# A change to a kernel

A Trainium2 kernel in raw Bass. Each change is traced through the code before it is run; then its result is given, and at the end why.

## The inputs

From the reference program:

~~~python
D_MODEL = 1024
BATCH = 1
SEQ = 512
DEPTH = 2
HEAD_DIM = 64
N_GROUP_HEADS = 4
GROUP_WIDTH = N_GROUP_HEADS * HEAD_DIM
MIX_WIDTH = 4 * GROUP_WIDTH
MLA_Q_RANK = 256
MLA_KV_RANK = 128
MLA_NOPE = 64
MLA_ROPE = 32
MLA_V = 64
SWA_KV_HEADS = 2
SWA_WINDOW = 128
IDX_HEADS = 8
IDX_DIM = 32
DSA_TOPK = 256
FOX_HEADS = 4
D_FF = 4 * D_MODEL
ROPE_THETA = 10000.0
Q_BLOCK = 128
EPS = 1e-6
IN_SPLITS = (
    MLA_Q_RANK, MLA_KV_RANK, MLA_ROPE,
    GROUP_WIDTH, SWA_KV_HEADS * HEAD_DIM, SWA_KV_HEADS * HEAD_DIM,
    GROUP_WIDTH, GROUP_WIDTH, GROUP_WIDTH, IDX_HEADS * IDX_DIM, IDX_DIM, IDX_HEADS,
    GROUP_WIDTH, GROUP_WIDTH, GROUP_WIDTH, FOX_HEADS,
)
IN_WIDTH = sum(IN_SPLITS)
DEPTH_2 = 1
DN_HEADS = 8
DN_DK = 128
DN_DV = 128
DN_QK_WIDTH = DN_HEADS * DN_DK
DN_WIDTH = DN_HEADS * DN_DV
CONV_K = 4
CHUNK = 64
DIL_CONFIGS = ((128, 1), (512, 4), (2048, 16))
HEADS_PER_GROUP = 4
ATTN_HEADS = HEADS_PER_GROUP * len(DIL_CONFIGS)
ATTN_HEAD_DIM = 64
def setup_inputs(seed=0):
    out = dict(first_inputs(seed))
    for name, value in second_inputs(seed + 1).items():
        if name != "x":
            out[name + "_2"] = value
    return out
def setup_inputs(seed=0):
    import zlib
    import numpy as np
    out = dict(_drawn_inputs(seed))
    spreads = {}
    factors = {'mla_q_norm': 8.0,
     'mla_kv_norm': 5.834,
     'swa_sinks': 8.0,
     'fox_b_f': 2.816,
     'norm_w_2': 6.739,
     'ada_b_2': 7.878,
     'a_log_2': 2.984,
     'dn_norm_w_2': 8.0,
     'final_norm_w_2': 2.79}
    for name, (base, spread) in spreads.items():
        noise = np.random.default_rng([zlib.crc32(name.encode()), seed]).standard_normal(out[name].shape)
        drawn = base * np.exp(spread * noise) if base else spread * noise
        out[name] = __import__('jax').numpy.asarray(drawn.astype(out[name].dtype))
    for name, factor in factors.items():
        out[name] = (out[name] * factor).astype(out[name].dtype)
    return out
~~~

## The kernel

This version passes the check below. Parts that the changes do not touch are left out, as marked.

~~~python
import itertools
from contextlib import ExitStack, contextmanager
import numpy as np
import concourse.bass as bass
from concourse import mybir
F32 = mybir.dt.float32
F32R = mybir.dt.float32r
BF16 = mybir.dt.bfloat16
ACT = mybir.ActivationFunctionType
ALU = mybir.AluOpType
AX_X = mybir.AxisListType.X
P = 128
S = 512
D = 1024
T = S // P
KD = D // P
DEPTH = 2
# ... lines 18 to 31 left out
VALUES_W = V_MLA + 256
def tok(name):
    return PLACE[name]
QA, KA, BQ, BK, CQ, CK, QI, KI, DQ, DK = 0, 4, 8, 10, 12, 14, 16, 18, 19, 21
# ... lines 36 to 40 left out
SPLIT_RING = 3
SLOT = 1056
PAIR_SLOT = 1088
class Chain:
    def __init__(self, eng, sem):
        self.eng, self.sem, self.n = eng, sem, 0
# ... lines 47 to 51 left out
    for _ in range(n):
        pe.matmul(bank[:, 0:P], ident_half[:], ident_half[:], start=True, stop=True)
class WeightRing:
    def __init__(self, nc, ctx):
        self.buf = ctx.enter_context(nc.sbuf_tensor("weight_ring", [P, RING, SLOT], F32))
        self.pairs = ctx.enter_context(nc.sbuf_tensor("weight_pairs", [P, SPLIT_RING, 2, PAIR_SLOT], F32R))
        self.landed = [ctx.enter_context(nc.semaphore(f"weights_landed_{i}")) for i in range(RING)]
        self.rounded = ctx.enter_context(nc.semaphore("weights_rounded"))
        self.split = ctx.enter_context(nc.semaphore("weights_split"))
# ... lines 61 to 109 left out
    def sems(self):
# ... lines 111 to 116 left out
def stage(nc, names):
    with ExitStack() as ctx:
        sems = [ctx.enter_context(nc.semaphore(n)) for n in names.split()]
        yield sems
        clear(nc, sems)
class Part:
    def __init__(self, nc, ctx):
        self.nc, self.ctx, self.block, self.made = nc, ctx, None, []
    def sems(self, prefix, names):
# ... lines 126 to 144 left out
def spread(ap, axis, n):
    ap = ap.unsqueeze(axis)
    shape = list(ap.shape)
    shape[axis] = n
    return ap.broadcast_to(shape)
Q_NORM, KV_NORM, PER_LAYER = 0, 2, 4
def opening(nc, sb, psum, weights, x, operand, small, a):
    ident = sb("ident", [P, P])
# ... lines 153 to 155 left out
    ident_half = sb("ident_half", [P, P], BF16)
# ... lines 157 to 159 left out
    sinks = sb("sinks", [P, DEPTH, 4])
# ... lines 161 to 167 left out
    with ExitStack() as ctx:
        early = ctx.enter_context(nc.sbuf_tensor("early_root", [P, 1], F32))
        window = ctx.enter_context(nc.sbuf_tensor("window", [P, 2 * P], F32))
# ... lines 171 to 174 left out
        with stage(nc, TAIL_SEMS + " filled cleared masked formed gains_landed vectors_landed others_landed "
                   "vectors_turned stored halved x_landed_0 x_landed_1 x_landed_2 x_landed_3") as sems, nc.Block() as block:
            filled, cleared, masked, formed, gains_landed, vectors_landed, others_landed, vectors_turned, stored, halved = sems[-14:-4]
# ... lines 178 to 246 left out
            def _(act):
                act.wait_ge(filled, 2)
                act.activation(early[:], eps[:], ACT.Sqrt)
                for t in range(T):
                    act.wait_ge(x_landed[t], 16)
                    norm.square(act, t)
                    norm.root(act, t)
                for t in range(T - 1):
                    norm.high(act, t)
                weights.high(act, 1 - SPLIT_RING)
                norm.high(act, T - 1)
                act.wait_ge(stored, 1)
                act.activation(silu_c[:], cols[:, 8:16], ACT.Silu)
            @block.tensor
            def _(pe):
                pe.wait_ge(masked, 1)
                pe.wait_ge(halved, 1)
                keep_busy(pe, psum[:, 7, :], ident_half, 40)
                for t in range(T):
                    norm.turn(pe, t)
                    if t < T - 1:
                        keep_busy(pe, psum[:, 7, :], ident_half, 12)
                pe.wait_ge(norm.low_rows, 2)
                pe.wait_ge(gains_landed, 16 * 2 * DEPTH)
                n = DEPTH * PER_LAYER
                pe.transpose(psum[:, 0, 0:n], gain_rows[:], ident[0:n, 0:n]).then_inc(vectors_turned, 1)
                pe.wait_ge(vectors_landed, 16 * 5)
                pe.transpose(psum[:, 1, 0:64], vec_rows[:], ident[0:64, 0:64])
                pe.transpose(psum[:, 1, 64:160], conv_rows[:], ident[0:96, 0:96]).then_inc(vectors_turned, 1)
                pe.wait_ge(norm.low_rows, 4)
                keep_busy(pe, psum[:, 2, :], ident_half, 60)
            @block.gpsimd
            def _(pool):
                own = Chain(pool, masked)
                pool.wait_ge(filled, 1)
                own(pool.affine_select(out=ident[:], in_=ident[:], compare_op=ALU.not_equal, fill=1.0, base=0,
                                       pattern=[[-1, P]], channel_multiplier=1))
                pool.wait_ge(filled, 4)
                own(pool.affine_select(out=causal[:], in_=causal[:], compare_op=ALU.is_ge, fill=MASKED, base=S - P,
                                       pattern=[[-1, S]], channel_multiplier=1))
                own(pool.affine_select(out=window[:], in_=window[:], compare_op=ALU.is_ge, fill=MASKED, base=P,
                                       pattern=[[-1, 2 * P]], channel_multiplier=1))
                own(pool.affine_select(out=window[:], in_=window[:], compare_op=ALU.is_gt, fill=MASKED, base=0,
                                       pattern=[[1, 2 * P]], channel_multiplier=-1))
    return ((ident, ones, causal, (ident_half, causal_half, window_half), gate_forms, eps),
            (gains, sinks, forget_bias), (cols, conv_cols, head_vecs, gate_row, silu_c))
TAIL_SEMS = ("gain_landed tile_done summed gated squared totalled rooted renormed squared_again rooted_again scaled turned "
             "high_rows low_rows tail_own")
class Norm:
    def __init__(self, psum, x, weights, ident, eps, small, work, operand, sems, again=None, ident_half=None):
        self.ident_half = ident_half
        self.SLOTS, self.TURNS = work.shape[1] - 1, 2
        self.psum, self.x, self.weights, self.ident, self.eps = psum, x, weights, ident, eps
        self.rows, self.gain, self.operand = work[:, 0:self.SLOTS, :], work[:, self.SLOTS, :], operand
        self.halves = [small[:, 0:4], small[:, 4:8]]
        self.total, self.root_of, self.rstd = small[:, 8:12], small[:, 12:16], small[:, 16:20]
# ... lines 303 to 397 left out
class Residual(Norm):
    def products(self, pe, start, lhs, chunks, per_half, written=None, freed=None, between=None):
        psum, weights = self.psum, self.weights
# ... lines 401 to 407 left out
        psum, weights = self.psum, self.weights
# ... lines 409 to 438 left out
    def add(self, dve, c, t, end, gate=None):
# ... lines 440 to 447 left out
        if gate is not None:
            row, buf = gate
# ... lines 450 to 452 left out
            dve.tensor_tensor(buf[:, n % 2, :], prod, row[:, cols], ALU.mult).then_inc(self.gated, 1)
# ... lines 454 to 494 left out
        if self.operand is not None:
            weights.high(act, end - SPLIT_RING + 1)
            self.high(act, T - 1)
class Job:
    def __init__(self, scores, width, mask, scale, values, sink=None, sinks=None):
# ... lines 500 to 516 stand in the diff
    def _(pe):
        def scores(p):
            pair = (2 * p, 2 * p + 1)
            if freed is not None and p < len(freed[1]):
                pe.wait_ge(freed[0], freed[1][p])
            for j in pair:
                if j >= SB:
                    pe.wait_ge(powered, j - SB + 1)
            for i in range(len(jobs[2 * p].scores)):
                for j in pair:
                    lhs, rhs = jobs[j].scores[i]
                    pe.matmul(psum[:, j % SB, 0:jobs[j].width], lhs, rhs, start=(i == 0), stop=False)
            for j in pair:
                first = jobs[j].width - jobs[j].mask.shape[1]
                pe.matmul(psum[:, j % SB, first:jobs[j].width], ident_half[:], jobs[j].mask, start=False,
# ... lines 532 to 538 stand in the diff
                    elif split_copies:
                        pe.wait_ge(copied_act, p)
                    else:
                        pe.wait_ge(copied_act, j - 1)
                for b in range(jobs[j].width // P):
                    mm = pe.transpose(psum[:, TB + j % 2, b * P:(b + 1) * P],
                                      probs[:, j % PB, b * P:(b + 1) * P], ident[:])
                mm.then_inc(turned, 1)
        def values(p):
# ... lines 548 to 578 stand in the diff
                    pe.wait_ge(sem, count_needed)
            if 0 <= p - VALUES < pairs:
                values(p - VALUES)
            if p == TURN:
                for sem, count_needed in turns_ready:
                    pe.wait_ge(sem, count_needed)
            if 0 <= p - TURN < pairs:
# ... lines 586 to 593 stand in the diff
        def largest(j):
            dve.wait_ge(scored, j + 1)
            dve.tensor_reduce(stats[:, 4, j:j + 1], psum[:, j % SB, 0:jobs[j].width], AX_X, ALU.max).then_inc(found, 1)
        def shift(j):
            job = jobs[j]
            dve.wait_ge(found, j + 1)
            if job.sink is None:
                dve.tensor_scalar(stats[:, 0, j:j + 1], stats[:, 4, j:j + 1], -job.scale, None,
                                  ALU.mult).then_inc(shifted, 1)
# ... lines 603 to 615 stand in the diff
            dve.wait_ge(turned, j + 1)
# ... lines 617 to 637 stand in the diff
            dve.tensor_tensor(low, psum[:, OUT + run % 2, :], high.bitcast(F32), ALU.subtract).then_inc(stored_low, 1)
        count, step, needed, picked = besides or (0, None, 0, None)
        n_besides = 0
        def beside(p, times):
            nonlocal n_besides
            for _ in range(times):
# ... lines 644 to 650 left out
        for p in range(pairs + STORE + 1):
            if count and p == needed:
                assert n_besides == count
                dve.wait_ge(besides_done, count)
            if p < pairs:
                largest(2 * p)
# ... lines 657 to 678 stand in the diff
            act.wait_ge(shifted, j + 1)
            if j >= PB:
                act.wait_ge(turned, j - PB + 1)
            act.activation(probs[:, j % PB, 0:job.width], psum[:, j % SB, 0:job.width], ACT.Exp,
                           bias=stats[:, 0, j:j + 1], scale=job.scale,
                           accum_out=stats[:, 1, j:j + 1]).then_inc(powered, 1)
        def copy(j):
            w = jobs[j].width
            act.wait_ge(turned, j + 1)
            if j >= 2:
# ... lines 689 to 695 stand in the diff
            if 0 <= p - TURN < pairs:
                copy(2 * (p - TURN))
                if not split_copies:
                    copy(2 * (p - TURN) + 1)
# ... lines 700 to 712 stand in the diff
        w = weights.take(pe)
        for kk in range(w[0].shape[1]):
            if written is not None:
                pe.wait_ge(written, k + 1)
            for t in range(T):
                tile = slice(t * P, (t + 1) * P)
# ... lines 719 to 723 left out
def product_by_channels(pe, psum, banks, weights, pair, chunks, written=None):
# ... lines 725 to 728 left out
        for h, bank in enumerate(banks):
# ... lines 730 to 738 left out
def rows(w, k0, kk, c0, c1):
# ... lines 740 to 745 left out
class OutputProducts:
    def __init__(self, part, prefix, psum, x, weights, ident, ident_half, eps, small, work, lhs, per_half):
        self.per_half, self.weights, self.lhs, self.psum = per_half, weights, lhs, psum
        self.block = part.block
        self.tail = Residual(psum, x, weights, ident, eps, small, work, lhs, part.sems(prefix, TAIL_SEMS),
                             ident_half=ident_half)
        self.first = self.start = None
    def first_half(self, pe, stored_low, banks_freed):
        k, self.start = 0, self.weights.taken
        for i in range(self.per_half):
            w = self.weights.take(pe)
            for kk in range(w[0].shape[1]):
                if k == 0:
                    pe.wait_ge(*banks_freed)
                pe.wait_ge(stored_low, k + 1)
# ... lines 761 to 777 left out
        def _(sp):
            weights.send(sp, start + 1)
            sp.wait_ge(*rows_read)
            tail.load_gain(sp, gain_row)
            weights.send(sp, start + 2 * per_half - 1)
            tail.gain_loaded(sp)
        @self.block.tensor
        def _(pe):
            finish_woven(self.first)
            tail.second_half(pe, self.lhs, KD, per_half)
        @self.block.scalar
        def _(act):
            tail.finish_act(act, start, per_half)
        @self.block.vector
        def _(dve):
            tail.finish_dve(dve, start, per_half)
# ... lines 794 to 805 left out
def layers(nc, psum, x, operand, weights, consts, vectors, plans, small, besides_last, a):
    ident, ones, causal, (ident_half, causal_half, window), gate_forms, eps = consts
    all_gains, all_sinks, all_forget_bias = vectors
    table_rows = nc.inline_tensor(tables(), name="position_tables")
    for l, (_, n_out, n_down) in enumerate(plans):
        lay = ExitStack()
        def sb(name, shape, ctx=lay, dtype=F32):
            return ctx.enter_context(nc.sbuf_tensor(f"{name}_{l}", shape, dtype))
        gains = all_gains[:, l * PER_LAYER:(l + 1) * PER_LAYER]
        sinks = all_sinks[:, l, :]
        forget_bias = all_forget_bias[:, l:l + 1]
        last = l == DEPTH - 1
        with part(nc) as layer:
            with ExitStack() as mix:
                values = sb("values", [P, T, VALUES_W], mix)
# ... lines 821 to 827 left out
                with ExitStack() as ctx:
                    n_selected, held, scores_ready, turns_ready, values_ready, picked = front(
                        layer, f"front_{l}", psum, weights, operand, turned, values, sb("latents", [P, T, LATENT_W], ctx), gates,
                        chosen, gains, forget_bias[:, 0:1], gate_forms, small, ident, ident_half, causal,
                        sb("position_table", [P, TABLE_W], ctx)[:], table_rows,
                        sb("latent_t", [P, 3, 2, S], ctx, F32R)[:], sb("gate_work", [P, 3, S], ctx)[:], best, select)
                mixed = operand
                with ExitStack() as ctx:
                    jobs = layer_jobs(turned, values, gates, kept, causal_half, window, sinks)
# ... lines 837 to 847 stand in the diff
                              output.fill(stored_low, (powered, n_jobs)))
                output.rest((scored, n_jobs // 4), a["norm2"][l:l + 1, :])
            besides = besides_last() if last else (None, None)
            with ExitStack() as ctx:
                hidden = sb("hidden", [P, KH, 2, S], ctx, F32R)
                work = sb("mlp_work", [P, 3, D], ctx)
                mlp(layer, f"mlp_{l}", (output.tail.low_rows, 2 * T), psum, x, weights, operand, hidden, KH, work, n_down // 2,
# ... lines 855 to 857 left out
class Modulation:
    LAG, SLOTS = 2, 3
# ... lines 860 to 874 left out
    def add(self, dve):
        i = self.n_added
        if i < self.count:
            k, part = i // 3, i % 3
            row, total = self.buf[:, i % self.SLOTS, :], self.sums[:, part, :]
# ... lines 880 to 888 left out
class UpProjection:
    B = 3
    def __init__(self, psum, weights, turned_x, hidden, n, work, start, sems, summed=None):
        self.summed = summed
        self.psum, self.weights, self.turned_x, self.hidden, self.n, self.start = psum, weights, turned_x, hidden, n, start
        flat = work[:].rearrange("p r d -> p (r d)").rearrange("p (b s) -> p b s", s=S)
        self.relu, self.square = flat[:, 0:self.B], flat[:, self.B:2 * self.B]
        self.rectified, self.squared, self.rounded, self.low = sems
# ... lines 897 to 937 left out
def mlp(part, prefix, input_ready, psum, x, weights, operand, hidden, n, work, per_half, ident, ident_half, eps, small, gain_row,
        besides=(None, None)):
# ... lines 940 to 947 left out
    sems, block = part.sems(prefix, names), part.block
# ... lines 949 to 954 left out
        _, masks = besides[0]
# ... lines 956 to 961 left out
    def _(sp):
        for f in range(n):
            weights.send(sp, start + f + 1)
            if f == 0:
                sp.wait_ge(*input_ready)
            if modulation is not None:
                modulation.send(sp)
        weights.send(sp, second)
        if modulation is not None:
            sp.dma_start(gate_row[:], gate_source.to_broadcast([P, D])).then_inc(biases_landed, 16)
        for f in range(n):
            weights.send(sp, second + f + 1)
            if modulation is not None:
                modulation.send(sp)
        weights.send(sp, down + per_half // 2)
        sp.wait_ge(low, n)
        tail.load_gain(sp, gain_row)
        if modulation is not None:
            sp.wait_ge(modulation.added, modulation.count)
            for i, row in enumerate(bias_rows):
                sp.dma_start(biases[:, i, :], row.to_broadcast([P, D])).then_inc(biases_landed, 16)
        weights.send(sp, end - 1)
        tail.gain_loaded(sp)
    if masks is not None:
        @block.gpsimd
        def _(pool):
            pool.wait_ge(*input_ready)
            masks(pool, Chain(pool, masked))
# ... lines 990 to 1020 left out
    def _(pe):
        pe.wait_ge(*input_ready)
        up_1.products(pe)
        for c in range(2):
            pe.wait_ge(rectified_1, n - 4 + 4 * c)
            product_by_tokens(pe, psum, 4 * c, weights, hidden, per_half, n, low_1)
        up.products(pe)
        tail.products(pe, down, hidden, n, per_half, low, ((rectified, n - 4), (rectified, n)), rows_between)
    @block.scalar
    def _(act):
        up_1.rectify(act)
        for i in range(first_down, second):
            weights.high(act, i)
        up.rectify(act)
        tail.finish_act(act, down, per_half)
    @block.vector
    def _(dve):
        up_1.squares(dve, modulation)
        for c in range(2):
            for i in range(per_half):
                weights.low(dve, first_down + c * per_half + i)
            dve.wait_ge(weights.items_done, first_down + (c + 1) * per_half)
            for t in range(T):
                cols = slice(c * 512, (c + 1) * 512)
                dve.tensor_tensor(x[:, t, cols], psum[:, 4 * c + t, :], x[:, t, cols], ALU.add).then_inc(summed_1, 1)
        up.squares(dve, modulation)
        dve.wait_ge(summed_1, 2 * T)
        tail.finish_dve(dve, down, per_half, None, between)
# ... lines 1049 to 1051 left out
SWAPPED = (BK, BQ, BQ + 1, CQ, CQ + 1, CK, CK + 1)
PAIR_TILES = ((KI, BK), (QI, QI + 1), (BQ, BQ + 1), (CQ, CQ + 1), (CK, CK + 1), (DQ, DQ + 1), (DK, DK + 1))
PAIR_COLS = (("ki", "ki", "ki", "ki", "bk"), ("qi",), ("bq",), ("cq_",), ("ck_",), ("dq",), ("dk",))
TOKEN_COLS = dict(A=("cv", "w"), B=("cq", "ckv", "kr", "f"), C=("bv", "dv"))
LATENT_W = 420
FRONT = ([("pair", 0), ("pair", 1)] + [("tokens", "A")] + [("pair", 2), ("pair", 3), ("pair", 4)] + [("tokens", "B")]
         + [("pair", 5), ("pair", 6), ("ukv", None), ("uq", None), ("tokens", "C")])
TABLE_W = 4 * S + P
def tables():
# ... lines 1061 to 1064 left out
    found = np.zeros((P, TABLE_W), np.float32)
# ... lines 1066 to 1094 left out
def front(part, prefix, psum, weights, operand, turned, values, lat, gates, chosen, gains, forget_bias, gate_forms, small, ident, ident_half, causal,
# ... lines 1096 to 1109 left out
    n_ring = len(SWAPPED)
# ... lines 1111 to 1125 left out
    sems, block, held = part.sems(prefix, names), part.block, {}
# ... lines 1127 to 1129 left out
     kr_permuted, kr_sined, q_permuted, q_sined, pool_own, copied_bk) = sems
# ... lines 1131 to 1164 left out
    def _(pe):
# ... lines 1166 to 1170 left out
        def dense():
            for kind, which, i, last, slot, d in steps():
# ... lines 1173 to 1181 left out
                elif kind == "tokens":
# ... lines 1183 to 1185 left out
                    per, width = w[0].shape[1], w[0].shape[2]
# ... lines 1187 to 1348 left out
    def _(dve):
        own = Chain(dve, dve_own)
# ... lines 1351 to 1432 left out
        def turn_q():
            for s in range(2):
                for hh in range(2):
                    h = 2 * s + hh
                    dve.wait_ge(q_permuted, h + 1)
                    dve.wait_ge(roped_pool, n_ring + 1 + (1 if h == 3 else 0))
                    dve.tensor_tensor(q_tmp(h), psum[64:96, 2 * ((9 + s) % 2) + hh, :], sin_32[64:96],
                                      ALU.mult).then_inc(q_sined, 1)
# ... lines 1441 to 1444 left out
    def _(pool):
        own = Chain(pool, pool_own)
        own(pool.memset(turned[0:64, KA, :], 0.0))
        pool.wait_ge(table_landed, 16)
        for r, tile in enumerate(SWAPPED):
# ... lines 1450 to 1453 left out
            if tile == BK:
                own(pool.tensor_tensor(turned[64:128, BK + 1, :], x[64:128], other[64:128], ALU.add))
                pool.tensor_tensor(x[0:64], x[0:64], other[0:64], ALU.add).then_inc(roped_pool, 1)
            else:
                pool.tensor_tensor(x, x, other, ALU.add).then_inc(roped_pool, 1)
        pool.wait_ge(tokens_stored, 2 * T)
        pool.wait_ge(squared, 2 * T)
        pool.tensor_copy(spread_f.rearrange("p t (h c) -> p t h c", h=4),
                         spread(lat[:, :, LATENT_W - 4:LATENT_W], 3, 32)).then_inc(repeated, 1)
# ... lines 1463 to 1465 left out
        for h in (1, 2, 3):
            own(pool.tensor_tensor(keys_rope(h), keys_rope(0), q_tmp(KR_TMP), ALU.add))
        pool.tensor_tensor(keys_rope(0), keys_rope(0), q_tmp(KR_TMP), ALU.add).then_inc(roped_pool, 1)
        for h in range(4):
            pool.wait_ge(q_permuted, h + 1)
# ... lines 1471 to 1477 stand in the diff
def select_keys(chosen, kept, best):
    per_tile = 2 * TOP_K // 8 + 1
    def step(dve, i):
        t, i = 1 + i // per_tile, i % per_tile
        s = chosen[:, t - 1, 0:(t + 1) * P]
        if i == per_tile - 1:
# ... lines 1484 to 1488 left out
def layer_jobs(turned, values, gates, chosen, causal, window, sinks):
    jobs = []
    for group in JOB_ORDER:
        for pair in range(2):
# ... lines 1493 to 1536 left out
GROUPS = 3
# ... lines 1538 to 1563 left out
    before, sums_of_taps, squares, soft, sigmoids, scratch = work
# ... lines 1565 to 1586 left out
        def _(sp):
            sp.dma_start(x_kept[:], x[:]).then_inc(x_stored, 16)
            weights.send(sp, end)
            sp.wait_ge(x_stored, 16)
# ... lines 1591 to 1774 left out
        def _(pool):
            pool.wait_ge(x_stored, 16)
            for c in range(2 * H):
                if c < H:
                    pool.wait_ge(evicted, c + 1)
                    src = tokens(k_tok, c)
                else:
                    pool.wait_ge(activated, c + 1)
                    src = by_token(tiles[c])
                if c >= H + NSQ:
                    pool.wait_ge(turned, c - NSQ + 1)
                elif c >= NSQ:
                    pool.wait_ge(reduced, c - NSQ + 1)
                pool.tensor_tensor(by_token(squares[c % NSQ]), src, src, ALU.mult).then_inc(squared, 1)
def woven(order, held=None, **programs):
# ... lines 1790 to 1796 left out
    for _ in program:
# ... lines 1798 to 1813 left out
def delta(nc, psum, weights, turned_x, spilled, staging, q_t, k_t, k_tok, v_tok, decay_rows, beta_t, tok_cols, last_decay,
# ... lines 1815 to 1822 left out
    READ, OUT, ADDED, DENSE, SLOTS = 3, 4, 5, 6, 3
    start = weights.taken
    pairs = n_dense // 2
# ... lines 1826 to 2225 left out
def row_gate_products(part, psum, weights, pair, pair_ready, merged, gate_ready, bank_free):
    start = weights.taken
    end = start + KD
    times_done, = part.sems("rows", "times_done")
    block = part.block
    @block.sync
    def _(sp):
        weights.send(sp, end)
    @block.tensor
    def _(pe):
        pe.wait_ge(*pair_ready)
        for c in range(0, KD, 2):
            pe.wait_ge(*bank_free[c // 2])
            product_by_channels(pe, psum, ((c + 4) % 8, (c + 5) % 8), weights, pair, KD)
    @block.scalar
    def _(act):
        for c in range(KD):
            weights.high(act, start + c + 1)
    @block.vector
    def _(dve):
        for c in range(KD):
            weights.low(dve, start + c + 1)
            dve.wait_ge(weights.items_done, start + 2 * (c // 2) + 2)
            dve.wait_ge(gate_ready, c + 1)
            dve.tensor_tensor(merged[:, c, :], psum[:, (c + 4) % 8, :], merged[:, c, :], ALU.mult).then_inc(times_done, 1)
# ... lines 2251 to 2259 left out
def second_items(w_in, w_proj_a, w_proj_b, w_out):
    one = lambda w: w.rearrange("o r c -> (o r) c")
    win, wa, wb, wout = (one(w) for w in (w_in, w_proj_a, w_proj_b, w_out))
    KB = wb.shape[0] // P
# ... lines 2264 to 2271 left out
def second_part(nc, psum, x, turned_x, weights, consts, vectors, masks, plan, small, out, a):
    ident, ones, causal, (ident_half, causal_half, window), gate_forms, eps = consts
    cols, conv_cols, head_vecs, gate_row, silu_c = vectors
    decay_mask, level_masks, window_incl_half, residues_half = masks
    _, n_conv, n_out, KB = plan
    n_conv += weights.taken
    with ExitStack() as all2:
        def sb(name, shape, ctx=all2, dtype=F32):
            return ctx.enter_context(nc.sbuf_tensor(name, shape, dtype))
# ... lines 2281 to 2299 left out
                                    (sb("before", [P, 3, S + 3], c2), sb("tap_sums", [P, 2, S], c2), [b[:, i, :] for b in (sb("squares", [P, 2, S], c2),
                                      x[:, 3, :].rearrange("p (i s) -> p i s", i=2)) for i in range(2)],
                                     sb("soft", [H, 2, S], c2), sb("sigmoids", [2 * H, S], c2)[:],
                                     (x[0:H, 0, :].rearrange("p (a s) -> p a s", a=2), x[0:H, 2, 0:4 * T], x[0:H, 1, 0:S],
                                      x[0:H, 1, S:2 * S])), n_conv, (x, x_kept))
# ... lines 2305 to 2317 left out
        with ExitStack() as ctx:
            y_pair = sb("y_pair", [P, KD, 2, S], ctx, F32R)
            q = sb("q_dilated", [P, KB, S], ctx)
            stats = sb("stats_2", [P, 5, 2 * GROUPS * 2 * T], ctx)
            y = x[:].rearrange("p t d -> p (t d)").rearrange("p (c s) -> p c s", s=S)[:, 0:KB, :]
            k = k_t[:, 0:KB, :]
            v = q_t.rearrange("p c s -> p (c s)")[:, 0:T * KB * P].rearrange("p (t c) -> p t c", t=T)
            with part(nc) as merge:
                stored, v_stored, low, gate_ready = projected_and_gated(
                    merge, psum, weights, turned_x, v_tok, q_t, y_pair, merged, k_t.rearrange("p c s -> p (c s)"), spilled, cols,
                    ident, sb("o_stats", [P, 4, T * H], ctx), y, q, k, v, KB)
# ... lines 2329 to 2335 stand in the diff
                        merge, scores_done, powers_done, psum, weights, turned_x, q_t, k, spilled[2 * H:2 * H + KB], y, y_pair,
                        stats, sb("lse", [4, GROUPS, S], c2), sb("top", [4, 2, S], c2), sb("pair", [4, 2, P], c2), ident, KB)
                merged_and_last_products(
                    merge, gate_stored, banks_weighed, y_low, z_weighted, psum, weights, y_pair, KB, q_t, merged, turned_x, x,
                    x_kept, ident, eps, small, qk[:].rearrange("p n s -> p (n s)")[:, D:6 * D].rearrange("p (r d) -> p r d", d=D),
                    n_out // 2, a["final_norm_w_2"].rearrange("(o d) -> o d", o=1), gate_row, qk[:, 0:2, :], out)
PROJECT_ORDER = ("dense dense gated dense gated dense gated dense gated dense gated dense gated dense gated dense gated dense gated "
                 "dense gated dense dense dense dense dense gated dense dense dense").split()
def projected_and_gated(part, psum, weights, operand, o_tok, z, y_pair, gate_a, junk, spilled, cols, ident, o_stats, v_t, q, k, v, C):
    base = weights.taken
    pairs = 3 * C // 2
    N_STATS = T * H
    order = PROJECT_ORDER
    found = [(dst[:, c, :], c // 2) for dst in (v_t, q, k) for c in range(C)]
    def by_head(ap):
        return ap.rearrange("p (h c) -> p h c", h=H)
    (z_landed, gate_landed, stored, o_squared, o_mean, o_root, o_own, o_scaled, z_ready, turned, gated, high, low, v_turned,
     v_stored, gate_ready) = part.sems("heads", "z_landed gate_landed stored o_squared o_mean o_root o_own o_scaled z_ready "
                                       "turned gated high low v_turned v_stored gate_ready")
    block = part.block
    @block.sync
    def _(sp):
        sp.dma_start(z, spilled[0:H].rearrange("c p s -> p c s")).then_inc(z_landed, 16)
        def dense():
            for d in range(2 * pairs):
                weights.send(sp, base + d + 1)
                if d == 12:
                    sp.wait_ge(turned, H)
                    sp.dma_start(gate_a, spilled[H:2 * H].rearrange("c p s -> p c s")).then_inc(gate_landed, 16)
                yield
        woven(order, dense=dense())
    @block.tensor
    def _(pe):
        def dense():
            for p in range(pairs):
                if p >= 2:
                    pe.wait_ge(stored, 2 * (p - 1))
# ... lines 2373 to 2409 left out
    def _(act):
# ... lines 2411 to 2423 left out
        def gated_steps():
# ... lines 2425 to 2445 left out
            for c in range(C):
# ... lines 2447 to 2449 left out
                act.activation(v[:, :, c * P:(c + 1) * P], psum[:, 4 + c % 4, :].rearrange("p (t c) -> p t c", t=T),
                               ACT.Copy).then_inc(v_stored, 1)
# ... lines 2452 to 2458 left out
    def _(dve):
        own = Chain(dve, o_own)
# ... lines 2461 to 2464 left out
        def gated_steps():
# ... lines 2466 to 2472 left out
            for t in range(T):
                o = by_head(o_tok[:, t, :])
                dve.tensor_tensor(o, o, spread(o_stats[:, 3, t * H:(t + 1) * H], 2, P), ALU.mult).then_inc(o_scaled, 1)
            yield
            for half in range(2):
# ... lines 2478 to 2483 left out
                for h in range(4 * half, 4 * half + 4):
                    dve.wait_ge(high, h + 1)
                    dve.tensor_tensor(y_pair[:, h, 1, :], z[:, h, :], y_pair[:, h, 0, :].bitcast(F32),
                                      ALU.subtract).then_inc(low, 1)
# ... lines 2488 to 2490 left out
def dilated_attention(part, ready, freed, psum, q, k, v, y, stats, C, window_incl, causal, residues, ident, ident_half, sb):
    jobs = []
    for g in range(GROUPS):
        for pair in range(2):
            for b, i in itertools.product(range(T), (2 * pair, 2 * pair + 1)):
# ... lines 2496 to 2499 left out
                keys = slice(blocks[0] * P, (b + 1) * P)
                mask = (window_incl[:, 2 * P - w:2 * P], causal[:], residues[:])[g]
                jobs.append(Job([(q[r:r + 64, c, b * P:(b + 1) * P], k[r:r + 64, c, keys])], w, mask, 64 ** -0.5,
                                [v[:, kb, c * P + r:c * P + r + 64] for kb in blocks]))
    stores = [(permuted(y[:, c, :], c // 2), lambda bank, g=c // 2: in_order(bank, g), None)
# ... lines 2505 to 2512 stand in the diff
def gate_and_merge_weights(part, scores_done, powers_done, psum, weights, operand, gate_b, z, spilled_z, y, y_pair, stats, lse, top, pair, ident, C):
    base = weights.taken
    order = GATE_ORDER
    (z_landed, stored, logged, z_ready, weighted, turned, dve_own, summed_lse, powered, spread_done, weighed, high,
     low) = part.sems("merge", "z_landed stored logged z_ready weighted turned dve_own summed_lse powered spread_done "
                      "weighed high low")
    block = part.block
    @block.sync
    def _(sp):
        sp.wait_ge(*scores_done)
        sp.dma_start(z, spilled_z.rearrange("c p s -> p c s")).then_inc(z_landed, 16)
        weights.send(sp, base + KD)
        sp.wait_ge(z_landed, 16)
    @block.tensor
    def _(pe):
        def dense():
            for p in range(KD // 2):
                if p == 0:
                    pe.wait_ge(*powers_done)
                if p >= 2:
                    pe.wait_ge(stored, 2 * (p - 1))
# ... lines 2534 to 2542 left out
        def merge():
# ... lines 2544 to 2571 left out
    def _(act):
# ... lines 2573 to 2582 left out
        def merge():
# ... lines 2584 to 2601 left out
    def _(dve):
        own = Chain(dve, dve_own)
# ... lines 2604 to 2607 left out
        def merge():
# ... lines 2609 to 2649 left out
    def _(pool):
        for c in range(C):
            pool.wait_ge(z_ready, c + 1)
            pool.tensor_tensor(y[:, c, :], y[:, c, :], z[:, c, :], ALU.mult).then_inc(weighted, 1)
    return stored, weighed, low, weighted
def merged_and_last_products(part, gate_stored, banks_weighed, y_low, z_weighted, psum, weights, y_pair, C, gate_b, merged, operand, x, x_kept, ident, eps, small, work, per_half,
# ... lines 2656 to 2658 left out
    sems = part.sems("last", TAIL_SEMS + " x_landed gate_taken merged_done high low out_landed")
    block = part.block
# ... lines 2661 to 2663 left out
    def _(sp):
        weights.send(sp, start + 1)
        sp.wait_ge(y_low, C)
        sp.dma_start(x[:], x_kept[:]).then_inc(x_landed, 16)
        weights.send(sp, last)
        sp.wait_ge(z_weighted, C)
        tail.load_gain(sp, gain_row)
        weights.send(sp, last + 2 * per_half)
        for t in range(T):
            sp.wait_ge(tail.scaled, t + 1)
            sp.dma_start(out[0, t * P:(t + 1) * P, :], tail.rows[:, t % T, :]).then_inc(out_landed, 16)
        sp.wait_ge(out_landed, 16 * T)
    @block.tensor
    def _(pe):
        for c in range(0, KD, 2):
            if c < 4:
                pe.wait_ge(gate_stored, 6 + c)
            else:
                pe.wait_ge(banks_weighed, C)
            product_by_channels(pe, psum, (c, c + 1), weights, y_pair, C, y_low if c == 0 else None)
        tail.products(pe, last, operand, KD, per_half, low, ((gate_taken, T), (gate_taken, KD)))
    @block.scalar
    def _(act):
        def round_merged(c):
            act.wait_ge(merged_done, c + 1)
            act.activation(operand[:, c, 0, :], merged[:, c, :], ACT.Copy).then_inc(high, 1)
        for c in range(KD):
            weights.high(act, start + c)
            if c >= 2:
                round_merged(c - 2)
        round_merged(KD - 2)
        round_merged(KD - 1)
        tail.finish_act(act, last, per_half)
    @block.vector
    def _(dve):
        def rest(c):
            dve.wait_ge(high, c + 1)
            dve.tensor_tensor(operand[:, c, 1, :], merged[:, c, :], operand[:, c, 0, :].bitcast(F32),
                              ALU.subtract).then_inc(low, 1)
        for c in range(KD):
            weights.low(dve, start + c)
            dve.wait_ge(weights.items_done, start + 2 * (c // 2) + 2)
            dve.tensor_tensor(gate_b[:, c, :], psum[:, c, :], gate_b[:, c, :], ALU.mult).then_inc(gate_taken, 1)
            dve.wait_ge(gate_taken, c + 1)
            dve.tensor_tensor(merged[:, c, :], merged[:, c, :], gate_b[:, c, :], ALU.add).then_inc(merged_done, 1)
            if c:
                rest(c - 1)
        rest(KD - 1)
        dve.wait_ge(low, KD)
        dve.wait_ge(x_landed, 16)
        tail.finish_dve(dve, last, per_half, (gate_row, products))
def program(nc, a, out):
    with ExitStack() as ctx:
        def sb(name, shape, dtype=F32, ctx=ctx):
            return ctx.enter_context(nc.sbuf_tensor(name, shape, dtype))
        psum = ctx.enter_context(nc.psum_tensor("psum", [P, 8, 512], F32))
# ... lines 2720 to 2760 left out
~~~

## The check

Each version is built for the chip and then run in the instruction-level simulator with its race detector on. The run must end, and the outputs must be finite and agree with the reference within bounds. A version can fail by a data race, a semaphore race, a deadlock, NaN or inf, wrong values, a read of memory that it has not written, or a refusal by the build. The simulator fills memory that was never written with NaN and refuses most reads of bytes that still belong to an earlier tile. The race detector takes semaphore waits and drains, with what follows from them, as order. Queue order serves between TensorE's matmuls and transposes, except in the row-tile case below; on another engine it does not order a compute instruction's write after an earlier compute instruction's read, whatever the distance. It also counts as data races, when nothing orders them, two engines on one PSUM bank and 32-partition quadrant, reads included; two matmuls from different row tiles of one tiling mode into one bank and quadrant; and two Pool instructions in which different Q7 cores both read or both write the same 16 partitions, the cores being counted from each operand's start partition. A wait on an engine's compute instruction covers its earlier compute instructions. Most reads of SBUF or PSUM bytes last written under another tensor's name are refused, padding included.

## Change 1, to the kernel above

~~~diff
--- before.py
+++ after.py
@@ -500,17 +500,17 @@
         self.scores, self.width, self.mask, self.scale = scores, width, mask, scale
         self.values, self.sink, self.sinks = values, sink, sinks
 RUN = 8
-TURN, VALUES, SINKS, FINISH, FLIP, STORE = 2, 3, 4, 7, 8, 9
-def attention(block, psum, jobs, stores, ident, ident_half, probs, probs_t, o_rows, stats, sems, besides=None, ready=(),
+HOLD, TURN, VALUES, STORE = 1, 3, 4, 8
+def attention(block, psum, jobs, stores, ident, ident_half, probs, probs_t, stats, sems, besides=None, ready={},
               freed=None, turns_ready=(), values_ready=(), held=None, fill=None):
-    (scored, found, shifted, powered, turned, copied_act, copied_dve, valued, normed, flipped, stored, stored_low,
+    (scored, found, shifted, powered, inverted, normed, normed_dve, turned, copied_act, copied_dve, valued, stored, stored_low,
      dve_own, besides_done, sink_shifted, sink_powered) = sems
     in_pairs = stores[0][2] is not None
     split_copies = besides is None
     n, pairs, runs = len(jobs), len(jobs) // 2, len(jobs) // RUN
     SB, PB = 4, probs.shape[1]
     TB, OUT = 4, 6
-    with_sinks = [r for r in range(runs) if jobs[RUN * r].sinks is not None]
+    with_sinks = [p for p in range(pairs) if jobs[2 * p].sinks is not None]
     def at_run(p, lag):
         return (p - lag) // 4 if p >= lag and (p - lag) % 4 == 0 and (p - lag) // 4 < runs else None
     @block.tensor
@@ -532,7 +532,7 @@
                           stop=True).then_inc(scored, 1)
         def turn(p):
             for j in (2 * p, 2 * p + 1):
-                pe.wait_ge(powered, j + 1)
+                pe.wait_ge(normed_dve if j % 2 else normed, p + 1)
                 if p:
                     if split_copies and j % 2:
                         pe.wait_ge(copied_dve, p)
@@ -548,31 +548,26 @@
             run = 2 * p // RUN
             if run >= 2 and 2 * p % RUN == 0:
                 pe.wait_ge(stored_low if in_pairs else stored, run - 1)
-            for j in (2 * p, 2 * p + 1):
-                if split_copies and j % 2:
-                    pe.wait_ge(copied_dve, p + 1)
-                elif split_copies:
-                    pe.wait_ge(copied_act, p + 1)
-                else:
-                    pe.wait_ge(copied_act, j + 1)
-                col = 64 * (j % RUN)
-                nb = len(jobs[j].values)
-                for b, v in enumerate(jobs[j].values):
-                    mm = pe.matmul(psum[:, OUT + run % 2, col:col + 64], probs_t[:, j % 2, b * P:(b + 1) * P], v,
-                                   start=(b == 0), stop=(b == nb - 1))
-                mm.then_inc(valued, 1)
-        def flip(run):
-            pe.wait_ge(normed, run + 1)
-            for t in range(T):
-                mm = pe.transpose(psum[:, OUT + run % 2, t * P:(t + 1) * P], o_rows[:, run % 2, t * P:(t + 1) * P],
-                                  ident[:])
-            mm.then_inc(flipped, 1)
-        for sem, count_needed in ready:
-            pe.wait_ge(sem, count_needed)
+            pair = (2 * p, 2 * p + 1)
+            if split_copies:
+                pe.wait_ge(copied_act, p + 1)
+                pe.wait_ge(copied_dve, p + 1)
+            else:
+                pe.wait_ge(copied_act, 2 * p + 2)
+            tile = slice(P * (p % T), P * (p % T + 1))
+            nb = len(jobs[2 * p].values)
+            for b in range(nb):
+                for h, j in enumerate(pair):
+                    mm = pe.matmul(psum[64 * h:64 * h + 64, OUT + run % 2, tile], jobs[j].values[b],
+                                   probs_t[:, j % 2, b * P:(b + 1) * P], start=(b == 0), stop=(b == nb - 1))
+                    if b == nb - 1:
+                        mm.then_inc(valued, 1)
         for p in range(pairs + STORE + 1):
+            for sem, count_needed in ready.get(p, ()):
+                pe.wait_ge(sem, count_needed)
             if p < pairs:
                 scores(p)
-            if p == TURN - 1 and held is not None:
+            if p == HOLD and held is not None:
                 finish_woven(held["pe"])
             if p == VALUES:
                 for sem, count_needed in values_ready:
@@ -586,8 +581,6 @@
                 turn(p - TURN)
             if fill is not None and p in (pairs + TURN - 1, pairs + VALUES - 1):
                 fill(pe)
-            if at_run(p, FLIP) is not None:
-                flip(at_run(p, FLIP))
     @block.vector
     def _(dve):
         own = Chain(dve, dve_own)
@@ -603,13 +596,10 @@
             else:
                 dve.scalar_tensor_tensor(out=stats[:, 0, j:j + 1], in0=stats[:, 4, j:j + 1], scalar=-job.scale,
                                          in1=job.sink, op0=ALU.mult, op1=ALU.min).then_inc(shifted, 1)
-        def shift_sinks(run):
-            js = slice(RUN * run, RUN * (run + 1))
-            def by_pair(ap):
-                return ap.rearrange("p (t h) -> p t h", h=2)
-            dve.wait_ge(shifted, RUN * (run + 1))
-            dve.tensor_tensor(by_pair(stats[:, 3, js]), by_pair(stats[:, 0, js]), spread(jobs[RUN * run].sinks, 1, T),
-                              ALU.subtract).then_inc(sink_shifted, 1)
+        def shift_sinks(p):
+            js = slice(2 * p, 2 * p + 2)
+            dve.wait_ge(shifted, 2 * p + 2)
+            dve.tensor_tensor(stats[:, 3, js], stats[:, 0, js], jobs[2 * p].sinks, ALU.subtract).then_inc(sink_shifted, 1)
         def copy(p):
             j = 2 * p + 1
             w = jobs[j].width
@@ -617,21 +607,19 @@
             if p:
                 dve.wait_ge(valued, j - 1)
             dve.tensor_copy(probs_t[:, 1, 0:w], psum[:, TB + 1, 0:w]).then_inc(copied_dve, 1)
-        def finish(run):
-            js = slice(RUN * run, RUN * (run + 1))
-            dve.wait_ge(valued, RUN * (run + 1))
+        def invert(p):
+            js = slice(2 * p, 2 * p + 2)
+            dve.wait_ge(powered, 2 * p + 2)
             total = stats[:, 1, js]
-            if run in with_sinks:
-                dve.wait_ge(sink_powered, with_sinks.index(run) + 1)
+            if p in with_sinks:
+                dve.wait_ge(sink_powered, with_sinks.index(p) + 1)
                 own(dve.tensor_tensor(stats[:, 4, js], total, stats[:, 3, js], ALU.add))
                 total = stats[:, 4, js]
-            own(dve.reciprocal(stats[:, 2, js], total))
-            if run >= 2:
-                dve.wait_ge(flipped, run - 1)
-            def by_job(ap):
-                return ap.rearrange("p (j c) -> p j c", j=RUN)
-            dve.tensor_tensor(by_job(o_rows[:, run % 2, :]), by_job(psum[:, OUT + run % 2, :]),
-                              spread(stats[:, 2, js], 2, 64), ALU.mult).then_inc(normed, 1)
+            dve.reciprocal(stats[:, 2, js], total).then_inc(inverted, 1)
+            j = 2 * p + 1
+            row = probs[:, j % PB, 0:jobs[j].width]
+            dve.wait_ge(inverted, p + 1)
+            dve.tensor_scalar(row, row, stats[:, 2, j:j + 1], None, ALU.mult).then_inc(normed_dve, 1)
         def store_low(run):
             dve.wait_ge(stored, run + 1)
             high, _, low = stores[run]
@@ -657,22 +645,22 @@
                 largest(2 * p + 1)
                 shift(2 * p)
                 shift(2 * p + 1)
+                if p in with_sinks:
+                    shift_sinks(p)
                 beside(p, 6)
-            if p == TURN - 1 and held is not None:
+            if 0 <= p - 1 < pairs:
+                invert(p - 1)
+            if p == HOLD and held is not None:
                 finish_woven(held["dve"])
-            if at_run(p, SINKS) in with_sinks:
-                shift_sinks(at_run(p, SINKS))
             if split_copies and 0 <= p - TURN < pairs:
                 copy(p - TURN)
-            if at_run(p, FINISH) is not None:
-                finish(at_run(p, FINISH))
             if in_pairs and at_run(p, STORE) is not None:
                 store_low(at_run(p, STORE))
     @block.scalar
     def _(act):
-        def power_sinks(run):
-            js = slice(RUN * run, RUN * (run + 1))
-            act.wait_ge(sink_shifted, with_sinks.index(run) + 1)
+        def power_sinks(p):
+            js = slice(2 * p, 2 * p + 2)
+            act.wait_ge(sink_shifted, with_sinks.index(p) + 1)
             act.activation(stats[:, 3, js], stats[:, 3, js], ACT.Exp).then_inc(sink_powered, 1)
         def power(j):
             job = jobs[j]
@@ -689,7 +677,7 @@
                 act.wait_ge(valued, j - 1)
             act.activation(probs_t[:, j % 2, 0:w], psum[:, TB + j % 2, 0:w], ACT.Copy).then_inc(copied_act, 1)
         def store(run):
-            act.wait_ge(flipped, run + 1)
+            act.wait_ge(valued, RUN * (run + 1))
             out, bank_view, _ = stores[run]
             act.activation(out, bank_view(psum[:, OUT + run % 2, :]), ACT.Copy).then_inc(stored, 1)
         for p in range(pairs + STORE + 1):
@@ -700,13 +688,22 @@
             if p < pairs:
                 power(2 * p)
                 power(2 * p + 1)
-            if p == TURN - 1 and held is not None:
+                if p in with_sinks:
+                    power_sinks(p)
+            if p == HOLD and held is not None:
                 finish_woven(held["act"])
-            if at_run(p, SINKS) in with_sinks:
-                power_sinks(at_run(p, SINKS))
             if at_run(p, STORE) is not None:
                 store(at_run(p, STORE))
-ATTENTION_SEMS = ("scored found shifted powered turned copied_act copied_dve valued normed flipped stored stored_low "
+    @block.gpsimd
+    def _(pool):
+        if T in ready:
+            for sem, count_needed in ready[T]:
+                pool.wait_ge(sem, count_needed)
+        for j in range(0, n, 2):
+            pool.wait_ge(inverted, j // 2 + 1)
+            rows = probs[:, j % PB, 0:jobs[j].width]
+            pool.tensor_scalar(rows, rows, stats[:, 2, j:j + 1], None, ALU.mult).then_inc(normed, 1)
+ATTENTION_SEMS = ("scored found shifted powered inverted normed normed_dve turned copied_act copied_dve valued stored stored_low "
                   "dve_own besides_done sink_shifted sink_powered")
 def product_by_tokens(pe, psum, bank, weights, lhs, n_items, chunks, written=None, k=0):
     for i in range(n_items):
@@ -837,11 +834,12 @@
                     n_jobs = len(jobs)
                     stores = [(mixed[:, c, 0, :], lambda bank: bank, mixed[:, c, 1, :]) for c in range(KD)]
                     sems = layer.sems(f"mix_{l}", ATTENTION_SEMS)
-                    scored, powered, stored_low = sems[0], sems[3], sems[11]
+                    scored, powered, stored_low = sems[0], sems[3], sems[12]
                     output = OutputProducts(layer, f"out_{l}", psum, x, weights, ident, ident_half, eps, small,
                                             flat_turned[:, 0:3 * D].rearrange("p (r d) -> p r d", d=D), operand, n_out // 2)
-                    attention(layer.block, psum, jobs, stores, ident, ident_half, sb("probs", [P, 6, S], ctx),
-                              sb("probs_t", [P, 2, S], ctx), sb("o_rows", [P, 2, S], ctx),
+                    probs_t = sb("probs_t", [P, 2, S], ctx)
+                    sb("kept_free", [P, T * LATENT_W + TABLE_W - 2 * S], ctx)
+                    attention(layer.block, psum, jobs, stores, ident, ident_half, sb("probs", [P, 8, S], ctx), probs_t,
                               sb("stats", [P, 5, n_jobs], ctx), sems,
                               (select[0] - n_selected, lambda dve, i: select[1](dve, n_selected + i), 3 * n_jobs // 8, picked),
                               scores_ready, None, turns_ready, values_ready, held,
@@ -1471,7 +1469,8 @@
             own(pool.tensor_tensor(query_rope(h), query_rope(h), cos_32[64:96], ALU.mult))
             pool.wait_ge(q_sined, h + 1)
             pool.tensor_tensor(query_rope(h), query_rope(h), q_tmp(h), ALU.add).then_inc(roped_pool, 1)
-    scores_ready = ((raw_stored, 2 * len(PAIR_TILES) + 8), (q_sined, 4), (roped_pool, n_ring + 1 + 4), (copied_bk, 32))
+    scores_ready = {0: ((raw_stored, 2 * len(PAIR_TILES) + 8), (q_sined, 4), (roped_pool, n_ring + 1 + 2), (copied_bk, 32)),
+                    T: ((roped_pool, n_ring + 1 + 4),)}
     turns_ready = ((tokens_stored, 2 * T + T // 2),)
     values_ready = ((stored_dve, T - T // 2), (values_stored, 2))
     return n_selected, held, scores_ready, turns_ready, values_ready, (selected, n_selected)
@@ -2329,7 +2328,7 @@
                 times_done = row_gate_products(merge, psum, weights, y_pair, (low, H), merged, gate_ready,
                                                ((v_stored, KB), (v_stored, KB), (stored, 3 * KB), (stored, 3 * KB)))
                 scores_done, powers_done = dilated_attention(
-                    merge, ((stored, 3 * KB), (v_stored, KB)), (times_done, (KD - 2, KD)), psum, q, k, v, y, stats, KB,
+                    merge, {0: ((stored, 3 * KB), (v_stored, KB))}, (times_done, (KD - 2, KD)), psum, q, k, v, y, stats, KB,
                     window_incl_half, causal_half, residues_half, ident, ident_half, sb)
                 with ExitStack() as c2:
                     gate_stored, banks_weighed, y_low, z_weighted = gate_and_merge_weights(
@@ -2505,8 +2504,8 @@
               for c in range(C)]
     sems = part.sems("dilated", ATTENTION_SEMS)
     with ExitStack() as c2:
-        attention(part.block, psum, jobs, stores, ident, ident_half, sb("probs2", [P, 6, 2 * P], c2),
-                  sb("probs_t2", [P, 2, 2 * P], c2), sb("o_rows2", [P, 2, S], c2), stats, sems, None, ready, freed)
+        attention(part.block, psum, jobs, stores, ident, ident_half, sb("probs2", [P, 8, 2 * P], c2),
+                  sb("probs_t2", [P, 2, 2 * P], c2), stats, sems, None, ready, freed)
     scored, powered = sems[0], sems[3]
     return (scored, len(jobs)), (powered, len(jobs))
 GATE_ORDER = "dense merge dense merge dense merge dense merge dense merge dense merge dense merge dense".split()
~~~

### Trace

1. The hunks in the diff's order.
 - Lags become HOLD 1, TURN 3, VALUES 4, STORE 8. The flip, finish and `o_rows` go, and `with_sinks` counts pairs.
 - PE `turn` waits `normed` (even jobs) or `normed_dve` (odd jobs).
 - `values` writes bank OUT+run%2 transposed, partitions 64h to 64h+63, columns P*(p%T). `ready` becomes a dict.
 - DVE: `shift_sinks` works per pair, and `invert` replaces `finish`.
 - ACT: `power_sinks` works per pair, and `store` waits `valued`.
 - A Pool block scales even jobs in place. The semaphore list changes.
 - Layer: `sems[12]`, `probs_t` first, then `kept_free`, then `probs` with 8 slots.
 - `scores_ready` asks for two roped queries at pair 0 and four at pair 4.
 - Dilated attention: `ready` as a dict, `probs2` with 8 slots.

2. Semaphore names. Both lists have 17 entries; index 3 is `powered`, 11 `stored`, 12 `stored_low`. The new index 12 agrees.

3. Operands of the new product. Out = values.T @ probs_t: stationary [128 keys, 64], moving [128 keys, 128 queries], out [64, 128]. The outputs start at partition 0 or 64, which are legal column tiles, and K is the full 128, so there is only one row tile. Do the interleaved starts destroy each other? By the Trainium skill's PSUM page, `first_mm` clears a bank only in the quadrants written: 0-1 for h=0, 2-3 for h=1. Pair p ends before p+1 starts, and a cleared bit leaves finished columns intact. In the dilated jobs a run is four b values times two heads, so column p%4 is token tile b and partition half h is the head, as the flip produced.

4. Probability slots. `power(j)` waits `turned >= j-7`. For j=8 that is job 0. Job 0 is transposed only after `normed >= 1`, so ACT, Pool and PE are chained on slot 0. Odd job 9 waits turned 2, after `normed_dve >= 1`. Pool reads probs after `inverted`, which DVE raises after `powered >= 2p+2`; the chain covers ACT's write. Pool does not touch PSUM, and its pointer scalar is SBUF fp32 [P,1].

5. Statistics. For sinks, `own(... stats[:, 4, js] ...)` overwrites maxima that `shift` read. `powered >= 2p+2` follows ACT's wait for `shifted`, so the write is after the read. The reciprocal feeds the DVE scalar through `dve.wait_ge(inverted, p + 1)`. The sink exponent has `sink_shifted` and `sink_powered` by list position. Whether every job of a sink run carries `sinks` stands in left-out lines of `layer_jobs`; nothing printed contradicts it.

6. Deadlock, middle trip p=10. PE: scores(10) needs powered 18 (pair 8); values(6) needs the copies of pair 6 (ACT trip 9, after turn(6) in PE trip 9); turn(7) needs normed 8, from invert(7) in DVE trip 8. ACT copies pair 7, then powers pair 10. Nothing needs a later trip. Start: turn(0) in trip 3 waits Pool, which first finishes four query ropes; those need only front work. End, pairs=32: turn(31) at 34, values(31) at 35, store(7) at 36, loop to 40. `fill` runs at 34 and 35. Stores through run 6 come at trip 32, while run 7 needs only values(31), emitted earlier in trip 35. The definition of `fill` is left out. The old fills stood at 33 and 34 with run 6 as the newest flip, so the new places allow at least as much.

7. Copies and output banks. `copy(j)` waits `valued >= j-1`. The increments come h=0 then h=1, so copy(2p) with 2p-1 covers job 2p-2, which used slot 0. The next odd copy waits for 2p, which covers slot 1. PE reuses bank 6 for run 2 after `stored_low >= 1` or `stored >= 1`. ACT reads after valued 8(run+1), DVE after `stored`. No two engines meet on the bank.

8. Early start of the scores. PE pairs 0-3 run after `roped_pool >= n_ring+3`, while Pool may still rope queries 2 and 3. `JOB_ORDER` is left out. If MLA comes first, which the gain load waiting for a quarter of the scores suggests, pairs 0-3 use heads 0 and 1, and heads 2 and 3 start at pair 4 with all four ropes awaited.

9. Which old bytes are written meanwhile? Front words: latents 0-1679, table 1680-3855, latent_t 3856-6927, gate_work 6928-8463. New: probs_t 0-1023, kept_free 1024-3855 (1680+2176-1024=2832), probs 3856-7951, stats 7952-8271. Growth stays below the front's peak. Pool still reads `cos_32`, taken to lie in the table; the gap leaves it alone. Probs_t is written only after a transpose, hence after `normed`, and Pool's `roped_pool` wait stands before it; so any latents use by roping is finished. Latent_t is read by PE products preceding the scores; ACT writes follow `scored`.

10. Does `q_tmp(2)` or `q_tmp(3)` lie in gate_work? That would collide with stats or with slots 6 and 7, since DVE writes stats at pair 0. The wait `1 if h == 3` shows three reused rows. Three rows fit gate_work (1536 words) and also latents (1680 words). The definition is left out. The gap reserving latents plus table, with only the late-written probs_t in it, fits temporaries in latents. The printed lines establish no collision, and this remains the main uncertainty.

11. Held work. `HOLD = 1` equals the old TURN-1. DVE's invert(0) before it needs powered 2, raised in ACT trip 0. Its placement closes no cycle.

12. lse and top later cover probs2 and probs_t2. ACT's last `store` waits for all `valued`, and DVE's last copy waits for all `turned`; both imply Pool's scaling ended. Score banks still wait `times_done` 6 and 8; turn(0) follows the wait for 8, which covers banks 4-7.

13. Weighing. Counts, banks, slots and the new products agree. The riskiest access is Pool's remaining query roping beside the early writes of probs and stats; for the table and latents it is closed by `kept_free` and by Pool's wait before `normed`, while for gate_work it hangs on an unprinted definition. The forecast is a pass, with a data race there as the main alternative.

Verdict before the run: it passes the check (chance of passing: 66 in 100).

### Result

The version passed the check. It also gave the right result on a Trainium2 chip.

## Why change 1 passed

A near version failed with a data race:

~~~text
PsumBankConflict: PSUM bank conflict (core 0): PE WRITE(psum) and the earlier DVE READ(psum) both use PSUM bank 0, partitions 64-95, and nothing orders them: the earlier instruction is DVE instruction #187 and engine PE is only synchronized with DVE instructions through #177.
Prior Instruction I-1873 : DVE TensorTensor wait:S[front_0_roped_pool]>=8 out=[dt.float32@latents_0_set+108544:[[1680, 32], [1, 512]]] in=[dt.float32@psum_set+262144:[[4096, 32], [1, 512]], dt.float32@position_table_0_set+140800:[[2176, 32], [1, 512]]] op=AluOpType.mult  update:S[front_0_q_sined]++1
[cut]
~~~

From that version to this one:

~~~diff
--- before.py
+++ after.py
@@ -697,4 +697,7 @@
     @block.gpsimd
     def _(pool):
+        if T in ready:
+            for sem, count_needed in ready[T]:
+                pool.wait_ge(sem, count_needed)
         for j in range(0, n, 2):
             pool.wait_ge(inverted, j // 2 + 1)
@@ -1467,7 +1470,7 @@
             pool.wait_ge(q_sined, h + 1)
             pool.tensor_tensor(query_rope(h), query_rope(h), q_tmp(h), ALU.add).then_inc(roped_pool, 1)
-    scores_ready = {0: ((raw_stored, 2 * len(PAIR_TILES) + 8), (q_sined, 2), (roped_pool, n_ring + 1 + 2), (copied_bk, 32)),
-                    T: ((q_sined, 4),)}
-    turns_ready = ((roped_pool, n_ring + 1 + 4), (tokens_stored, 2 * T + T // 2))
+    scores_ready = {0: ((raw_stored, 2 * len(PAIR_TILES) + 8), (q_sined, 4), (roped_pool, n_ring + 1 + 2), (copied_bk, 32)),
+                    T: ((roped_pool, n_ring + 1 + 4),)}
+    turns_ready = ((tokens_stored, 2 * T + T // 2),)
     values_ready = ((stored_dve, T - T // 2), (values_stored, 2))
     return n_selected, held, scores_ready, turns_ready, values_ready, (selected, n_selected)
~~~

The easiest place to break is pair 0. The old code awaited all four roped queries before any score; the change lets the scores start after two. `turn_q` reads `psum[64:96, 2 * ((9 + s) % 2) + hh, :]`: heads 0 and 1 in banks 2 and 3, heads 2 and 3 in banks 0 and 1. `scores(0)` writes banks 0 and 1. `(q_sined, 4)` under key 0, awaited before `scores(p)` through `ready.get(p, ())`, puts all four DVE reads first.

The near version had `(q_sined, 2)` there and `(q_sined, 4)` only at T. Its message names a DVE read of bank 0, partitions 64-95, waiting `roped_pool` >= 8. That is n_ring + 1 with n_ring = 7, and the psum offset 262144 is 64 * 4096, so the instruction is head 2's. PE was ordered with DVE only through #177, and the read is #187. The message and the skill page on PSUM agree on the rule: two engines may not meet unordered in one bank and quadrant.

Pool's last rope additions touch no PSUM, so they cannot meet the scores in a bank; the scores wait for them at T. By the message head 2's temporary lies in latents, at words 1024 to 1535, under `kept_free`; the definition of `q_tmp` is left out, and the others are taken to lie in latents too, under `probs_t` or `kept_free`. Pool's own wait for `roped_pool` precedes its first `normed`, and so the first write of `probs_t`. A version lacking only this Pool wait was not run.

The trace in hindsight. The forecast was right, but the trace missed the sharpest risk. Step 8 followed the early scores and weighed only Pool's roping; it never set DVE's reads of banks 0 and 1 against `scores(0)`, nor named `(q_sined, 4)`. Step 9 did close the overlap of `probs_t` with the roping temporaries by Pool's wait. Step 10 left open where those temporaries lie: the message puts head 2's output in latents at 108544 = 64 * 1680 + 1024, one row of 512 inside the 1680 words and not in gate_work. Step 8 rested on the left-out `JOB_ORDER`, step 5 on left-out lines of `layer_jobs`, step 6 on the left-out `fill`; the pass contradicts none of them.

To carry over. When a change lets matmuls start before an earlier phase has ended, list the PSUM banks which that phase's remaining reads on other engines use, and check that a wait covers each of them before the first matmul into the same bank and quadrant.
